# A change to a kernel

A Trainium2 kernel in raw Bass for eight cores. Each change is traced through the code before it is run; then its result is given, and at the end why.

## The inputs

From the reference program:

~~~python
D_MODEL = 1024
BATCH = 1
SEQ = 512
DEPTH = 1
CTX_LEN = 256
GRID_W = 64
A_HEADS = 8
A_DH = 64
A_DV = 2 * A_DH
A_WIDTH = A_HEADS * A_DV
H_HEADS = 8
H_DK = 128
H_DV = 128
H_WIDTH = H_HEADS * H_DV
CHUNK = 64
Q_BLOCK = 128
ROPE_BASE = 10000.0
EPS = 1e-6
IN_COLS = (
    ("attn_k", A_HEADS * 2 * A_DH),
    ("attn_v", A_WIDTH),
    ("hgrn_i", H_WIDTH),
    ("hgrn_f_fwd", H_HEADS * H_DK),
    ("hgrn_f_bwd", H_HEADS * H_DK),
    ("attn_q", A_HEADS * 2 * A_DH),
    ("hgrn_q", H_HEADS * H_DK),
    ("attn_z", A_WIDTH),
    ("hgrn_z", H_WIDTH),
    ("merge_gate", 2 * D_MODEL),
)
IN_WIDTH = (4 * A_HEADS * A_DH + A_WIDTH + H_WIDTH + 3 * H_HEADS * H_DK
            + A_WIDTH + H_WIDTH + 2 * D_MODEL)
kernel_name = "hybrid_diffattn_hgrn2_dit_layer"
_drawn_inputs = setup_inputs
def setup_inputs(seed: int = 0) -> dict:
    key = jax.random.key(seed)
    ks = jax.random.split(key, 24)
    D = D_MODEL
    def nrm(k, shape, s):
        return jax.random.normal(k, shape, jnp.float32) * s
    return {
        "x": nrm(ks[0], (BATCH, SEQ, D), 1.0),
        "c": nrm(ks[1], (BATCH, D), 1.0),
        "ctx": nrm(ks[2], (BATCH, CTX_LEN, D), 1.0),
        "c_ctx": nrm(ks[3], (D,), 1.0),
        "w_mod": nrm(ks[4], (DEPTH, D, 3 * D), D ** -0.5),
        "b_mod": nrm(ks[5], (DEPTH, 3 * D), 0.02),
        "norm_gain": 1.0 + nrm(ks[6], (DEPTH, D), 0.02),
        "w_in": nrm(ks[7], (DEPTH, D, IN_WIDTH), D ** -0.5),
        "q_norm_gain": 1.0 + nrm(ks[8], (DEPTH, A_DH), 0.02),
        "k_norm_gain": 1.0 + nrm(ks[9], (DEPTH, A_DH), 0.02),
        "lambda_q1": nrm(ks[10], (DEPTH, A_DH), 0.1),
        "lambda_k1": nrm(ks[11], (DEPTH, A_DH), 0.1),
        "lambda_q2": nrm(ks[12], (DEPTH, A_DH), 0.1),
        "lambda_k2": nrm(ks[13], (DEPTH, A_DH), 0.1),
        "subln_gain": 1.0 + nrm(ks[14], (DEPTH, A_DV), 0.02),
        "hgrn_lb_fwd": nrm(ks[15], (DEPTH + 1, H_HEADS * H_DK), 0.5),
        "hgrn_lb_bwd": nrm(ks[16], (DEPTH + 1, H_HEADS * H_DK), 0.5),
        "hgrn_norm_gain": 1.0 + nrm(ks[17], (DEPTH, H_DV), 0.02),
        "w_br_attn": nrm(ks[18], (DEPTH, A_WIDTH, D), A_WIDTH ** -0.5),
        "w_br_hgrn": nrm(ks[19], (DEPTH, H_WIDTH, D), H_WIDTH ** -0.5),
        "w_out": nrm(ks[20], (DEPTH, D, D), D ** -0.5),
    }
def setup_inputs(seed=0):
    import zlib
    import numpy as np
    out = dict(_drawn_inputs(seed))
    spreads = {}
    factors = {'b_mod': 3.099,
     'norm_gain': 7.153,
     'q_norm_gain': 8.0,
     'k_norm_gain': 8.0,
     'lambda_q1': 8.0,
     'lambda_q2': 4.428,
     'subln_gain': 8.0,
     'hgrn_lb_fwd': 8.0,
     'hgrn_lb_bwd': 8.0,
     'hgrn_norm_gain': 8.0}
    for name, (base, spread) in spreads.items():
        noise = np.random.default_rng([zlib.crc32(name.encode()), seed]).standard_normal(out[name].shape)
        drawn = base * np.exp(spread * noise) if base else spread * noise
        out[name] = jnp.asarray(drawn.astype(out[name].dtype))
    for name, factor in factors.items():
        out[name] = (out[name] * factor).astype(out[name].dtype)
    return out
~~~

## The kernel

This version passes the check below. Parts that the changes do not touch are left out, as marked.

~~~python
from contextlib import ExitStack
import concourse.bass as bass
from concourse import mybir
F32 = mybir.dt.float32
F32R = mybir.dt.float32r
I32 = mybir.dt.int32
ALU = mybir.AluOpType
ACT = mybir.ActivationFunctionType
AX = mybir.AxisListType
CORES = 8
P = 128
D = 1024
KB = D // P
# ... lines 14 to 16 left out
TOK = TL // CORES
NEAR = TL // 2 - TOK
FAR = TL // 2
TILES = T // P
HEADS = 8
DH = 64
HO = HEADS * TOK
LEVELS = 6
UC = 256
RING = 3
SLOTS = 3
KBLOCKS = 3 * D // UC
EPS = 1e-6
GRID_W = 64
LAM_INIT = 0.8 - 0.6
COL = {"k": 0, "v": 1024, "i": 2048, "f": 3072, "b": 4096, "q": 5120, "hq": 6144, "zA": 7168, "zH": 8192,
       "gA": 9216, "gH": 10240}
# ... lines 34 to 43 left out
MOD = [("mod", u) for i in range(D // UC) for u in (i, D // UC + i)]
TAIL = units_of("v", "wbh", "wba", "wo")
OWN = MOD + units_of("hq", "q", "zH", "zA", "gA", "gH") + TAIL
FINISHED = ("hq", "q", "zH", "zA", "gA", "gH", "gv", "i", "wbh", "wba", "wo")
def first_steps():
    steps, waiting, own = [], [], iter(units_of("hq", "q", "zH", "zA", "gA", "gH"))
    def step(*what):
        steps.append(what)
        while waiting:
            steps.append(("join",) + waiting.pop())
    def product():
        what = next(own)
        step("own", *what)
        waiting.append(what)
# ... lines 58 to 83 left out
    steps.append(("join",) + waiting.pop())
    return steps
STEPS = first_steps()
UNITS = list(MOD)
# ... lines 88 to 96 left out
PLAIN = [n for n, (m, u) in enumerate(UNITS) if m == "i"]
SPLIT = [n for n, (m, u) in enumerate(UNITS) if m in ("f", "b", "k") or (m, u) in OWN]
FIRST_TAIL = SPLIT.index(UNITS.index(TAIL[0]))
RAW = []
for _n, _unit in enumerate(UNITS):
    _t = _n - (len(UNITS) - len(TAIL))
    if _unit in MOD:
        RAW.append((0, 1, 2, RING)[_n % 4])
    elif _t >= 0 and _t % 4 == 3:
        RAW.append(RING if _t == 3 else RING + 1)
# ... lines 107 to 119 stand in the diff
    def __call__(self, ins):
        self.n += 1
        ins.then_inc(self.sem, 1)
        self.eng.wait_ge(self.sem, self.n)
def hybrid_layer(nc, a, out):
    with ExitStack() as ctx:
        def sem(name):
            return ctx.enter_context(nc.semaphore(name))
        top = [(nc.sbuf_base + 63) // 64 * 64]
        def place(name, shape, dt=F32, offset=None):
            size = 4
            for d in shape[1:]:
                size *= d
            if offset is None:
                offset = top[0]
                top[0] += (size + 31) // 32 * 32
            return nc.alloc_sbuf_tensor_at(name, shape, dt, offset=offset)
        small = place("small", [P, SMALL_COLS])
        masks = place("masks", [TOK, LEVELS + 1, TOK], I32)
        wraw = [place(f"wraw{i}", [P, KB, UC]) for i in range(RING)]
        prod = place("prod", [P, 2, UC])
# ... lines 141 to 145 left out
        zg = {"zH": place("zH_out", [P, HO]), "zA": place("zA_out", [P, HO]), "gH": hq,
              "gA": small[:, SMALL["pairs"].start:SMALL["pairs"].start + HO]}
        ones = place("ones", [P, P])
# ... lines 149 to 154 left out
        epsv, lamv, gqs, gAs, lame = (vecs[:, 0:1], vecs[:, 1:2], vecs[:, 2:3], vecs[:, 3:4], vecs[:, 4:6])
# ... lines 156 to 196 left out
        yHL = place("yHL", [P, KB, 2, TOK], F32R, offset=top[0] - 4096)
# ... lines 198 to 203 left out
        yH = place("yH", [P, HO], offset=A0)
        yA = place("yA", [P, HO], offset=A0 + 2048)
        mT = place("mT", [P, HO], offset=A0 + 4096)
        mH = place("mH", [P, HO], offset=A0 + 6144)
        yAL = place("yAL", [P, KB, 2, TOK], F32R, offset=A0 + 8192)
# ... lines 209 to 214 left out
        mHL = place("mHL", [P, KB, 2, TOK], F32R, offset=top[0] - 6144)
        KT = top[0]
        xt = place("xt", [P, TILES, D])
        qsq, qroot, qu, qcos, qsin, qr = (place(n, [P, HO], offset=KT + 2048 * i) for i, n in enumerate(
            ("qsq", "qroot", "qu", "qcos", "qsin", "qr")))
        gate_f = place("gate_f", [P, 2, HO], offset=KT + 12288)
        gate_k = place("gate_k", [P, 2, HO], offset=KT + 16384)
        gate_q = place("gate_q", [P, 2, HO], offset=KT + 20480)
        kT = place("kT", [P, HEADS, T], offset=KT)
        sumA = [place(f"sumA{k}", [P, HEADS, 2, TOK], F32R, offset=o) for k, o in enumerate(
# ... lines 225 to 231 stand in the diff
        cc = c["cc"].rearrange("p (k c) -> p k c", c=2)
        PS = ctx.enter_context(nc.psum_tensor("PS", [P, 8, 512], F32))
        ps = [PS[:, i, :] for i in range(8)]
        def two(i):
            return PS[:, i:i + 2, :].rearrange("p a b -> p (a b)")
# ... lines 237 to 243 stand in the diff
        dve_chain, act_chain, pool_chain = sem("dve_chain"), sem("act_chain"), sem("pool_chain")
        sig_c, sc_ready, mod_final = sem("sig_c"), sem("sc_ready"), sem("mod_final")
        ssx_ready, rrx_ready, diag_ready = sem("ssx_ready"), sem("rrx_ready"), sem("diag_ready")
        xT_ready, xT_copied, xT_last, h_ready = sem("xT_ready"), sem("xT_copied"), sem("xT_last"), sem("h_ready")
        h_hi, h_even, h_odd = sem("h_hi"), sem("h_even"), sem("h_odd")
        lb_ready, om_ready = sem("lb_ready"), sem("om_ready")
        lam_ready, lame_ready = sem("lam_ready"), sem("lame_ready")
        f_ready, b_ready, f_copied, b_copied = sem("f_ready"), sem("b_ready"), sem("f_copied"), sem("b_copied")
        silu_ready, kp_ready = sem("silu_ready"), sem("kp_ready")
        at_ready, at_copied = sem("at_ready"), sem("at_copied")
        qss_ready, qroot_ready, qu_ready = sem("qss_ready"), sem("qroot_ready"), sem("qu_ready")
        qrot_ready, qcos_ready, qbd_ready = sem("qrot_ready"), sem("qcos_ready"), sem("qbd_ready")
        mix_ready, mix_used, levels_ready, intra_used = (sem("mix_ready"), sem("mix_used"), sem("levels_ready"),
                                                         sem("intra_used"))
        kblk_ready, kblk_copied, ssn_ready, rrn_ready = (sem("kblk_ready"), sem("kblk_copied"), sem("ssn_ready"),
                                                         sem("rrn_ready"))
        u_ready, kn_ready = sem("u_ready"), sem("kn_ready")
        kT_ready, kT_copied = sem("kT_ready"), sem("kT_copied")
        ATh_ready, ATl_ready = sem("ATh_ready"), sem("ATl_ready")
        hk_ready, hkh_copied, hkl_copied = sem("hk_ready"), sem("hkh_copied"), sem("hkl_copied")
        sum_ready, sum_copied, sum_lower = sem("sum_ready"), sem("sum_copied"), sem("sum_lower")
        s_ready, max_ready, exp_ready, c_ready = sem("s_ready"), sem("max_ready"), sem("exp_ready"), sem("c_ready")
# ... lines 266 to 272 stand in the diff
            what, u = UNITS[n]
            if what in ("f", "b"):
                m, c0, w = a["w_" + what], u * P, P
            elif what == "mod":
                m, c0, w = a["w_mod"], u * UC, UC
            elif what == "gv":
                m, c0, w = a["w_mod"], 2 * D + u * UC, UC
# ... lines 280 to 284 left out
        def h_wait(eng, k):
            eng.wait_ge(h_odd if k % 2 else h_even, k // 2 + 1)
        def raw_wait(eng, n):
            eng.wait_ge(raw_in[RAW[n]], 16 * RAW[:n + 1].count(RAW[n]))
        def index(*unit):
            return UNITS.index(unit)
        def split_index(*unit):
            return SPLIT.index(index(*unit))
# ... lines 293 to 300 stand in the diff
                eng.wait_ge(kblk_ready, 3 * u + 3)
            elif what in ("f", "b"):
# ... lines 303 to 308 stand in the diff
        @block.sync
        def _(sp):
            sp.dma_start(small[:], a["small"]).then_inc(small_in, 16)
            for i in range(TILES // 2):
# ... lines 313 to 315 left out
            for n in range(len(UNITS)):
                before = BEFORE[n]
                if before is not None:
                    if before in SPLIT:
                        lo_wait(sp, SPLIT.index(before))
                    elif before in PLAIN:
                        sp.wait_ge(plain_used, PLAIN.index(before) + 1)
                    else:
                        sp.wait_ge(gacc_ready, UNITS[before][1] + 1)
                if RAW[n] >= RING and n >= len(MOD):
                    sp.wait_ge(sum_ready, KB if RAW[n] == RING else 2 * KB)
                src, w = unit_source(n)
                sp.dma_start(wraw[RAW[n]][:, :, 0:w], src).then_inc(raw_in[RAW[n]], 16)
# ... lines 329 to 334 left out
            for i, ks in enumerate((slice(0, 6), slice(6, KB))):
                sp.wait_ge(out_ready, i + 1)
                sp.dma_start(out[:, ks, :],
                             mT[:].rearrange("p (k t) -> p k t", k=KB)[:, ks, :]).then_inc(out_done[i], 16)
# ... lines 339 to 341 left out
        def _(pe):
            mm = nc.tensor.matmul
# ... lines 344 to 347 left out
            def product(what, u, both):
                o = OWN.index((what, u))
                m = split_index(what, u)
                lo_wait(pe, m)
                if o >= 2:
                    pe.wait_ge(prod_copied, o - 1)
                dst = ps[3 + o % 2][:, 0:UC]
                for k in range(KB):
                    mm(dst, both(k), split_buffer(m)[:, 0, k, :], start=(k == 0), stop=False)
                    last = mm(dst, both(k), split_buffer(m)[:, 1, k, :], start=False, stop=(k == KB - 1))
                last.then_inc(prod_ready, 1)
            def mod_product(u):
                o = OWN.index(("mod", u))
                m = split_index("mod", u)
                lo_wait(pe, m)
                if o >= 2:
                    pe.wait_ge(prod_copied, o - 1)
                dst = ps[3 + o % 2][0:4, 0:UC]
# ... lines 366 to 369 left out
                last.then_inc(prod_ready, 1)
            def mod_join(u):
                o = OWN.index(("mod", u))
                pair = o // 2
                pe.wait_ge(prod_copied, o + 1)
                if pair >= 2:
                    pe.wait_ge(mod_final, pair - 1)
                for cb in range(2):
                    j = 2 * (2 * (o % 2) + cb)
                    last = mm(ps[2 if pair % 2 else 7][:, j:j + 2], prod[0:4, o % 2, cb * P:(cb + 1) * P],
                              c["parts"][0:4, :], start=True, stop=True)
                last.then_inc(joined, 1)
            def join(what, u):
                o = OWN.index((what, u))
                pe.wait_ge(prod_copied, o + 1)
                if what == "v":
                    for cb in range(2):
                        j = 2 * u + cb
                        for part in range(2):
                            last = mm(ps[6][:, j * TOK:(j + 1) * TOK],
                                      prod_v[:, o % 2, (2 * cb + part) * P:(2 * cb + part + 1) * P], c["sel"],
                                      start=(part == 0), stop=(part == 1))
                    last.then_inc(joined, 1)
# ... lines 393 to 401 stand in the diff
                              start=True, stop=True)
                last.then_inc(joined, 1)
            def own_h(k):
                return hown[:, k, :, :].rearrange("p a t -> p (a t)")
            def scan_values(u):
                n = index("i", u)
                raw_wait(pe, n)
                if u == 0:
                    pe.wait_ge(own_free, FINISHED.index("i"))
# ... lines 411 to 415 left out
                last.then_inc(plain_used, 1)
            def attention_values(u):
                o = OWN.index(("v", u))
                m = split_index("v", u)
                lo_wait(pe, m)
                pe.wait_ge(prod_copied, o - 1)
                for cb in range(2):
                    dst = ps[3 + o % 2][:, cb * UC:(cb + 1) * UC].rearrange("p (a c) -> p a c", a=2)
                    for k in range(KB):
                        if u == 0 and cb == 0:
                            pe.wait_ge(sum_lower, k + 1)
                        last = mm(dst, sumA[k][:, 2 * u + cb, :, :].rearrange("p a t -> p (a t)"),
                                  split_buffer(m)[:, :, k, cb * P:(cb + 1) * P], start=(k == 0), stop=(k == KB - 1))
                last.then_inc(prod_ready, 1)
            def gate_f_logits(h):
                m = split_index("f", h)
                lo_wait(pe, m)
# ... lines 433 to 454 left out
            def scan_scores(h):
# ... lines 456 to 462 left out
                for t in range(TILES):
                    rows = slice(TOK, P) if t == 0 else slice(0, P)
                    dst = ps[6][rows, t * TOK:(t + 1) * TOK]
# ... lines 466 to 553 left out
            for i in range(2 * TILES):
# ... lines 555 to 558 left out
                for k in range(KB):
                    src = hT[:, k, part, t * P:(t + 1) * P].bitcast(F32)
# ... lines 561 to 573 left out
            def scores(h):
# ... lines 575 to 578 left out
                mm(ps[b + 1][:, 0:T - 512], qbd[:, h, :], kT[:, h, 512:T], start=True, stop=True).then_inc(s_ready, 1)
# ... lines 580 to 592 left out
            for d in range(KB):
                if d > 0:
                    scores(d)
                if d == 6:
                    pe.wait_ge(own_free, FINISHED.index("gv"))
                    pe.wait_ge(gacc_ready, 4)
                    for u in range(4):
                        for cb in range(2):
                            last = mm(ps[7][:, 2 * u + cb:2 * u + cb + 1], gacc[:, u, cb * P:(cb + 1) * P],
                                      ones[:, 0:1], start=True, stop=True)
                    last.then_inc(gv_ready, 1)
# ... lines 604 to 616 stand in the diff
            scan_values(1)
            pe.wait_ge(wTh_ready, HEADS)
            pe.wait_ge(wTl_ready, HEADS)
            for d in range(KB):
                token_sums(d, KB + d, wTh, wTl)
# ... lines 622 to 650 stand in the diff
            f = nc.scalar.activation
            def split_hi(m):
                n = SPLIT[m]
                w = P if UNITS[n][0] in ("f", "b") else UC
                raw_wait(act, n)
                j = m - FIRST_TAIL
                if j == 1:
                    act.wait_ge(plain_used, len(PLAIN))
                elif 0 <= j < len(wtail):
                    act.wait_ge(sum_ready, KB + {0: 3, 2: 6}.get(j, KB))
                elif m >= SLOTS:
                    split_wait(act, m - (SLOTS if m < FIRST_TAIL else len(wtail)))
                f(split_buffer(m)[:, 0, :, 0:w], wraw[RAW[n]][:, :, 0:w], ACT.Copy).then_inc(hi_ready, 1)
# ... lines 664 to 667 left out
            def prod_copy(what, u):
                o = OWN.index((what, u))
                rows = slice(0, 4 if what == "mod" else P)
                act.wait_ge(prod_ready, o + 1)
                if o >= 2:
                    act.wait_ge(joined, o - 1)
                if what == "v":
                    dst, src = prod_v[:, o % 2, :], ps[3 + o % 2]
                else:
                    dst, src = prod[rows, o % 2, :], ps[3 + o % 2][rows, 0:UC]
                f(dst, src, ACT.Copy).then_inc(prod_copied, 1)
            act.wait_ge(small_in, 16)
            f(modT[:, 0:KB, :], cc, ACT.Sigmoid).then_inc(sig_c, 1)
            for t in range(TILES):
                act.wait_ge(x_in[t // 2], 16)
                link(f(sqx[:], xt[:, t, :], ACT.Square, accum_out=ssx[:, t:t + 1]))
                if t % 2:
                    act.sem_inc(ssx_ready, 1)
# ... lines 686 to 689 left out
            def modulate(k):
# ... lines 691 to 695 left out
                src = xnT[:, k, 0, :]
                f(htmp[:, k % 4, 0:TL], src[:, 0:TL], ACT.Identity, scale=modT[:, KB + k, 0:1], bias=modT[:, k, 0:1])
                f(htmp[:, k % 4, TL:T], src[:, TL:T], ACT.Identity, scale=modT[:, KB + k, 1:2],
                  bias=modT[:, k, 1:2]).then_inc(h_ready, 1)
# ... lines 700 to 811 left out
            def hkh_copy(t):
                act.wait_ge(hk_ready, 2 * t + 1)
                f(hk[:, :, 0, t, :], two(2 * (2 * t % 3)).rearrange("p (k t) -> p k t", k=KB),
                  ACT.Copy).then_inc(hkh_copied, 1)
            for t in range(TILES):
# ... lines 817 to 822 left out
                if t >= 2 and t < 5:
                    at = slice(2 * t - 4, 2 * t - 2)
                    f(ATh[:, at, :], AT[:, at, :], ACT.Copy).then_inc(ATh_ready, 1)
            def softmax_exp(h):
# ... lines 827 to 831 left out
                act.sem_inc(exp_ready, 1)
            def sum_copy(n):
                act.wait_ge(sum_ready, n + 1)
                if n == KB:
                    act.wait_ge(s_ready, HEADS)
                if n < KB:
                    f(sumH[:, n, :], ps[n % 2], ACT.Copy).then_inc(sum_copied, 1)
                else:
                    f(sumA[n - KB][:, :, 0, :], ps[n % 2].rearrange("p (h t) -> p h t", h=HEADS),
                      ACT.Copy).then_inc(sum_copied, 1)
            def wT_hi(h):
                act.wait_ge(wT_ready, h + 1)
                f(wTh[:, :, h * TOK:(h + 1) * TOK], ps[6][:, 0:TILES * TOK].rearrange("p (t q) -> p t q", q=TOK),
                  ACT.Copy).then_inc(wTh_ready, 1)
            for d in range(KB):
                softmax_exp(d)
                sum_copy(d)
# ... lines 849 to 893 stand in the diff
            v = nc.vector
            def bc(ap, shape):
                return ap.to_broadcast(shape)
            def split_lo(m):
                n = SPLIT[m]
                w = P if UNITS[n][0] in ("f", "b") else UC
# ... lines 900 to 909 stand in the diff
            v.memset(qbd[:], 0.0)
            v.memset(lamv[:], 1.0)
            dve.wait_ge(small_in, 16)
            lbs = c["lb"].rearrange("p (d l h) -> p d l h", d=2, l=2)
            v.tensor_tensor(lbd[:], lbs[:, :, 1, :], lbs[:, :, 0, :], ALU.subtract).then_inc(lb_ready, 1)
            dve.wait_ge(sig_c, 1)
            link(v.tensor_tensor(cc, cc, modT[:, 0:KB, :], ALU.mult))
            link(v.tensor_copy(ccs[:, :, 0, :], cc))
            v.tensor_tensor(ccs[:, :, 1, :], cc, ccs[:, :, 0, :].bitcast(F32), ALU.subtract).then_inc(sc_ready, 1)
# ... lines 919 to 922 left out
            def mod_finish(i):
                sh, sc = slice(2 * i, 2 * i + 2), slice(KB + 2 * i, KB + 2 * i + 2)
                dve.wait_ge(joined, 2 * i + 2)
# ... lines 926 to 936 left out
            def h_lower_odd(k):
                if k % 2:
                    dve.wait_ge(h_hi, k + 1)
                    v.tensor_tensor(hown[:, k, 1, :], htmp[:, k % 4, 0:TOK], hown[:, k, 0, :].bitcast(F32), ALU.subtract)
                    v.tensor_tensor(hT[:, k, 1, :], htmp[:, k % 4, :], hT[:, k, 0, :].bitcast(F32),
                                    ALU.subtract).then_inc(h_odd, 1)
# ... lines 943 to 973 left out
            split_lo(len(MOD))
            for k in range(4, KB):
                h_parts(k)
# ... lines 977 to 984 stand in the diff
            v.tensor_tensor(cosl, cosl, bc(g, [P, 4, DH]), ALU.mult)
            for lo, src in ((0, 16), (16, 0), (32, 48), (48, 32)):
                v.tensor_tensor(sinl[:, :, lo:lo + 16], sinl[:, :, lo:lo + 16], bc(g[:, :, src:src + 16], [P, 4, 16]),
                                ALU.mult)
            v.tensor_scalar(gqs[:], c["gq"], DH ** -0.5, None, ALU.mult)
            v.tensor_scalar(gAs[:], c["gA"], 1.0 - LAM_INIT, None, ALU.mult)
# ... lines 991 to 993 left out
            v.tensor_reduce(lame[:], lam[:, 0:4:2, :], AX.X, ALU.add).then_inc(lam_ready, 1)
# ... lines 995 to 1032 left out
            def by_head(ap):
                return ap.rearrange("p (h t) -> p h t", h=HEADS)
            def maps(ap):
                return ap.rearrange("p (g d) -> p g d", d=DH)
            def finish(what):
                dve.wait_ge(zsig_ready, ("hq", "zH", "zA").index(what) + 1)
                dst = hq if what == "hq" else zg[what]
# ... lines 1040 to 1129 left out
            def softmax_coef(h):
# ... lines 1131 to 1135 left out
                v.tensor_scalar(cmat[:, h % 2, :], c["sel"], coef[:, h:h + 1], None, ALU.mult).then_inc(c_ready, 1)
            def wT_lo(h):
                dve.wait_ge(wTh_ready, h + 1)
                o = slice(h * TOK, (h + 1) * TOK)
                v.tensor_tensor(wTl[:, :, o], ps[6][:, 0:TILES * TOK].rearrange("p (t q) -> p t q", q=TOK),
                                wTh[:, :, o].bitcast(F32), ALU.subtract).then_inc(wTl_ready, 1)
            def gate_sums(us, ks):
                for k in ks:
                    for u in us:
                        if k == 0:
                            raw_wait(dve, index("gv", u))
# ... lines 1147 to 1152 left out
            for d in range(KB):
# ... lines 1154 to 1159 left out
                    wT_lo(d - 1)
                if d in gate_parts:
                    gate_sums(us, range(k + 1, k + 4))
                elif d == 6:
# ... lines 1164 to 1213 stand in the diff
                if bank == 7:
                    dve.wait_ge(xo_in, 16)
                v.tensor_tensor(y, y, xo[:, ks, :], ALU.add).then_inc(out_ready, 1)
        @block.gpsimd
        def _(pool):
            link = Chain(pool, pool_chain)
            g = nc.gpsimd
# ... lines 1221 to 1236 stand in the diff
                rsqrt(rrx[:, 2 * i:2 * i + 2], ssx[:, 2 * i:2 * i + 2], 1.0 / D, rrx_ready)
            for k in range(0, KB, 2):
                pool.wait_ge(h_hi, k + 1)
# ... lines 1240 to 1248 stand in the diff
                return (odd_tot if l % 2 else gate_f)[:, d, 0:HO >> l]
            def levels_start():
                pool.wait_ge(kp_ready, HEADS)
                link(g.tensor_tensor(mixK[:], gate_k[:, 0, :], gate_k[:, 1, :], ALU.add))
                pool.sem_inc(levels_ready, 1)
# ... lines 1254 to 1256 left out
                pool.sem_inc(levels_ready, 1)
            def level_join(l):
# ... lines 1259 to 1269 left out
                link(last)
                pool.sem_inc(levels_ready, 1)
            def key_rsqrt(i):
                pool.wait_ge(ssn_ready, i + 1)
                if i >= 2:
# ... lines 1275 to 1288 stand in the diff
                    pool.wait_ge(qu_ready, 1)
                    g.tensor_tensor(qcos[:].rearrange("p (h t) -> p h t", h=HEADS),
                                    qu[:].rearrange("p (h t) -> p h t", h=HEADS),
                                    c["coso"].unsqueeze(1).to_broadcast([P, HEADS, TOK]), ALU.mult
                                    ).then_inc(qcos_ready, 1)
            for i in range(TILES // 2):
                pool.wait_ge(ATh_ready, i + 1)
# ... lines 1296 to 1304 stand in the diff
    q = CORES - 1 - r if turned else r
    first = q * TOK
    after = np.arange(first + TOK, TL // 2)
    ahead = np.arange(first)[::-1]
    order = np.concatenate([np.arange(first, first + TOK), after, ahead, np.arange(TL // 2, TL)])
    is_ahead = np.concatenate([np.zeros(len(after)), np.ones(len(ahead))]).astype(np.float32)
# ... lines 1311 to 1320 left out
def shape_constants():
# ... lines 1322 to 1330 left out
    sel = (j[:, None] % TOK == i[None, :]).astype(np.float32)
# ... lines 1332 to 1335 left out
    return masks, np.eye(P, dtype=np.float32), pairs, sel, rot
# ... lines 1337 to 1348 left out
def kernel(x, c, ctx, c_ctx, w_mod, b_mod, norm_gain, w_in, q_norm_gain, k_norm_gain, lambda_q1, lambda_k1, lambda_q2,
# ... lines 1350 to 1357 left out
    masks, ident, pairs, sel, rot = shape_constants()
# ... lines 1359 to 1369 left out
    in_maps, orders = [], []
# ... lines 1371 to 1399 left out
~~~

## The check

Each version is built for the chip and then run in the instruction-level simulator with its race detector on. The run must end, and the outputs must be finite and agree with the reference within bounds. A version can fail by a data race, a semaphore race, a deadlock, NaN or inf, wrong values, a read of memory that it has not written, or a refusal by the build. The simulator fills memory that was never written with NaN and refuses most reads of bytes that still belong to an earlier tile.

## Change 1, to the kernel above

~~~diff
--- before.py
+++ after.py
@@ -107,13 +107,6 @@
     else:
         RAW.append((_n - len(MOD) - max(_t, 0) // 4) % RING)
 BEFORE = [max((m for m in range(n) if RAW[m] == RAW[n]), default=None) for n in range(len(UNITS))]
-def lower_on_pool(m):
-    what, u = UNITS[SPLIT[m]]
-    if m >= FIRST_TAIL:
-        return m - FIRST_TAIL in (2, 6, 8, 13)
-    return False
-LOWER = {True: [m for m in range(len(SPLIT)) if lower_on_pool(m)],
-         False: [m for m in range(len(SPLIT)) if not lower_on_pool(m)]}
 class Chain:
     def __init__(self, eng, sem):
         self.eng, self.sem, self.n = eng, sem, 0
@@ -225,7 +218,7 @@
             [KT + 4096 * i for i in range(4)] + [scans + 4096 * i for i in range(3)] + [HT + 40960])]
         sq = place("sq", [P, HO], offset=KT + 16384)
         root = place("root", [P, HO], offset=KT + 18432)
-        oS = place("oS", [P, HO], offset=KT + 20480)
+        mean_w = place("mean_w", [P, P], offset=KT + 20480)
         assert top[0] <= nc.sbuf_usable_end, (top[0], nc.sbuf_usable_end)
         c = {n: small[:, s] for n, s in SMALL.items()}
         ident = c["ident"]
@@ -237,7 +230,7 @@
         small_in, masks_in, xo_in, lam_in = sem("small_in"), sem("masks_in"), sem("xo_in"), sem("lam_in")
         x_in = [sem(f"x_in{i}") for i in range(TILES // 2)]
         raw_in = [sem(f"raw_in{i}") for i in range(RING + 2)]
-        hi_ready, lo_pool, lo_dve = sem("hi_ready"), sem("lo_pool"), sem("lo_dve")
+        hi_ready, lo_ready = sem("hi_ready"), sem("lo_ready")
         plain_used, gacc_ready = sem("plain_used"), sem("gacc_ready")
         prod_ready, prod_copied = sem("prod_ready"), sem("prod_copied")
         joined, own_free = sem("joined"), sem("own_free")
@@ -266,7 +259,7 @@
         wT_ready, wTh_ready = sem("wT_ready"), sem("wTh_ready")
         wTl_ready, zsig_ready = sem("wTl_ready"), sem("zsig_ready")
         gv_ready, o_copied = sem("gv_ready"), sem("o_copied")
-        oss_ready, oroot_ready = sem("oss_ready"), sem("oroot_ready")
+        oss_ready, oroot_ready, mean_ready = sem("oss_ready"), sem("oroot_ready"), sem("mean_ready")
         y_ready, yh_ready, yl_ready = sem("y_ready"), sem("yh_ready"), sem("yl_ready")
         out_ready, out_done = sem("out_ready"), [sem("out_done0"), sem("out_done1")]
         def unit_source(n):
@@ -293,8 +286,7 @@
         def split_buffer(m):
             return wsplit[m % SLOTS] if m < FIRST_TAIL else wtail[(m - FIRST_TAIL) % len(wtail)]
         def lo_wait(eng, m):
-            pool = lower_on_pool(m)
-            eng.wait_ge(lo_pool if pool else lo_dve, LOWER[pool].index(m) + 1)
+            eng.wait_ge(lo_ready, m + 1)
         def split_wait(eng, m):
             what, u = UNITS[SPLIT[m]]
             if what == "k":
@@ -303,6 +295,10 @@
                 eng.wait_ge(f_ready if what == "f" else b_ready, u + 1)
             else:
                 eng.wait_ge(prod_ready, OWN.index((what, u)) + 1)
+        def unit_columns(u):
+            return slice(u * HO // 4, (u + 1) * HO // 4)
+        def unit_blocks(u):
+            return slice(2 * u, 2 * u + 2)
         def own_wait(eng, what):
             eng.wait_ge(joined, OWN.index((what, 3)) + 1)
         block = ctx.enter_context(nc.Block())
@@ -393,9 +389,11 @@
                     return
                 if (what, u) == ("hq", 0):
                     pe.wait_ge(mod_final, 4)
+                elif (what, u) == ("wba", 0):
+                    pe.wait_ge(y_ready, 1 + 4)
                 elif u == 0:
-                    pe.wait_ge(own_free, FINISHED.index(what))
-                dst = ps[6 if (what, u) == ("wo", 3) else 7]
+                    pe.wait_ge(own_free, FINISHED.index("wba" if what == "wo" else what))
+                dst = ps[6 if what == "wba" else 2 if (what, u) == ("wo", 3) else 7]
                 for cb in range(2):
                     j = 2 * u + cb
                     last = mm(dst[:, j * TOK:(j + 1) * TOK], prod[:, o % 2, cb * P:(cb + 1) * P], c["sel"],
@@ -604,13 +602,34 @@
                 token_sums(d, d, ATh, ATl)
                 if d > 0:
                     weights_T(d - 1)
-            def norm_sums(n):
-                pe.wait_ge(o_copied, n + 1)
-                mm(ps[2], ones[:], sq[:], start=True, stop=True).then_inc(oss_ready, 1)
-            def keep_clock(n):
-                for _ in range(n):
-                    mm(ps[5], yAL[:, 0, :, :].rearrange("p a t -> p (a t)"),
-                       yAL[:, 0:4, :, :].rearrange("p k a t -> p (k a t)"), start=True, stop=True)
+            def scan_norm():
+                pe.wait_ge(o_copied, 1)
+                pe.wait_ge(mean_ready, 1)
+                mm(ps[2], mean_w[:], sq[:], start=True, stop=True).then_inc(oss_ready, 1)
+            def attention_norm(u):
+                pe.wait_ge(o_copied, 2 + u)
+                if u == 0:
+                    pe.wait_ge(y_ready, 1)
+                at = unit_columns(u)
+                mm(ps[2][:, at], mean_w[:], sq[:, at], start=True, stop=True).then_inc(oss_ready, 1)
+            def tail_product(what, u, k0=0, k1=KB):
+                src, first = {"wbh": (yHL, None), "wba": (yAL, 2), "wo": (mHL, 6)}[what]
+                o = OWN.index((what, u))
+                m = split_index(what, u)
+                if k0 == 0:
+                    lo_wait(pe, m)
+                    pe.wait_ge(prod_copied, o - 1)
+                    if (what, u) == ("wbh", 0):
+                        pe.wait_ge(yl_ready, 1)
+                dst = ps[3 + o % 2][:, 0:UC]
+                for k in range(k0, k1):
+                    if first is not None and k % 2 == 0 and u < 2:
+                        pe.wait_ge(yl_ready, first + k // 2)
+                    both = src[:, k, :, :].rearrange("p a t -> p (a t)")
+                    mm(dst, both, split_buffer(m)[:, 0, k, :], start=(k == 0), stop=False)
+                    last = mm(dst, both, split_buffer(m)[:, 1, k, :], start=False, stop=(k == KB - 1))
+                if k1 == KB:
+                    last.then_inc(prod_ready, 1)
             pe.wait_ge(sum_copied, KB)
             scan_values(0)
             weights_T(HEADS - 1)
@@ -622,29 +641,45 @@
                 if d in (1, 3):
                     scan_values(d // 2 + 2)
                 if d == 5:
-                    norm_sums(0)
-            for u in range(4):
-                attention_values(u)
-                if u > 0:
-                    join("v", u - 1)
+                    scan_norm()
+            attention_values(0)
+            attention_values(1)
+            join("v", 0)
+            attention_values(2)
+            join("v", 1)
+            attention_norm(0)
+            attention_values(3)
+            join("v", 2)
+            attention_norm(1)
+            tail_product("wbh", 0)
             join("v", 3)
-            pe.wait_ge(yl_ready, 1)
-            for u in range(4):
-                product("wbh", u, lambda k: yHL[:, k, :, :].rearrange("p a t -> p (a t)"))
-                if u == 0:
-                    norm_sums(1)
-                else:
-                    join("wbh", u - 1)
+            attention_norm(2)
+            tail_product("wbh", 1)
+            join("wbh", 0)
+            attention_norm(3)
+            tail_product("wbh", 2)
+            join("wbh", 1)
+            tail_product("wbh", 3)
+            join("wbh", 2)
+            tail_product("wba", 0)
             join("wbh", 3)
-            for what, src, n in (("wba", yAL, 2), ("wo", mHL, 3)):
-                if what == "wo":
-                    keep_clock(16)
-                pe.wait_ge(yl_ready, n)
-                for u in range(4):
-                    product(what, u, lambda k: src[:, k, :, :].rearrange("p a t -> p (a t)"))
-                    if u > 0:
-                        join(what, u - 1)
-                join(what, 3)
+            tail_product("wba", 1)
+            join("wba", 0)
+            tail_product("wba", 2)
+            join("wba", 1)
+            tail_product("wba", 3)
+            join("wba", 2)
+            tail_product("wo", 0, 0, 6)
+            join("wba", 3)
+            tail_product("wo", 1, 0, 6)
+            tail_product("wo", 0, 6, KB)
+            tail_product("wo", 1, 6, KB)
+            tail_product("wo", 2)
+            join("wo", 0)
+            join("wo", 1)
+            tail_product("wo", 3)
+            join("wo", 2)
+            join("wo", 3)
         @block.scalar
         def _(act):
             link = Chain(act, act_chain)
@@ -849,45 +884,92 @@
                 if d > 0:
                     wT_hi(d - 1)
             wT_hi(HEADS - 1)
-            def branch_copy(n, bank):
-                if n == 0:
-                    act.wait_ge(plain_used, len(PLAIN))
-                else:
-                    own_wait(act, "v")
-                f(sq[:], ps[bank], ACT.Square).then_inc(o_copied, 1)
-                f(oS[:], ps[bank], ACT.Copy)
-            def branch_root(n):
-                act.wait_ge(oss_ready, n + 1)
-                f(root[:], ps[2], ACT.Sqrt, scale=1.0 / P, bias=epsv[:, 0:1]).then_inc(oroot_ready, 1)
-            def upper(dst, src, n):
-                act.wait_ge(y_ready, n)
-                f(dst[:, :, 0, :], src[:].rearrange("p (k t) -> p k t", k=KB), ACT.Copy).then_inc(yh_ready, 1)
+            def scan_square():
+                act.wait_ge(plain_used, len(PLAIN))
+                f(sq[:], ps[7], ACT.Square).then_inc(o_copied, 1)
+            def attention_square(u):
+                act.wait_ge(joined, OWN.index(("v", u)) + 1)
+                if u == 0:
+                    act.wait_ge(oss_ready, 1)
+                at = unit_columns(u)
+                f(sq[:, at], ps[6][:, at], ACT.Square).then_inc(o_copied, 1)
+            def branch_root(n, at):
+                act.wait_ge(oss_ready, n)
+                f(root[:, at], ps[2][:, at], ACT.Sqrt, bias=epsv[:, 0:1]).then_inc(oroot_ready, 1)
+            def attention_root(u):
+                if u == 0:
+                    act.wait_ge(y_ready, 1)
+                branch_root(2 + u, unit_columns(u))
+            def scan_upper():
+                act.wait_ge(y_ready, 1)
+                f(yHL[:, :, 0, :], yH[:].rearrange("p (k t) -> p k t", k=KB), ACT.Copy).then_inc(yh_ready, 1)
+            def upper(dst, src, n, u):
+                act.wait_ge(y_ready, n + u)
+                f(dst[:, unit_blocks(u), 0, :], src[:, unit_columns(u)].rearrange("p (k t) -> p k t", k=2),
+                  ACT.Copy).then_inc(yh_ready, 1)
+            def attention_upper(u):
+                upper(yAL, yA, 2, u)
+            def merged_upper(u):
+                upper(mHL, mT, 6, u)
             for d in range(KB):
                 sum_copy(KB + d)
                 if d == 2:
                     split_hi(FIRST_TAIL)
                 elif d == 4:
-                    branch_copy(0, 7)
+                    scan_square()
                     split_hi(FIRST_TAIL + 1)
                 elif d == 5:
-                    branch_root(0)
+                    branch_root(1, slice(0, HO))
                     split_hi(FIRST_TAIL + 2)
-            copies = {3: ["v0"], 4: ["v1"], 5: ["v2"], 6: ["v3"], 8: ["wbh1", "wbh2"], 9: ["wbh3"], 10: ["wba0"],
-                      11: ["wba1"], 13: ["wba2", "wba3"], 15: ["wo0", "wo1", "wo2", "wo3"]}
-            for j in range(3, len(TAIL)):
+                elif d == 6:
+                    scan_upper()
+            def tail_hi(j):
                 split_hi(FIRST_TAIL + j)
-                if j == 3:
-                    upper(yHL, yH, 1)
-                elif j == 7:
-                    branch_copy(1, 6)
-                    prod_copy("wbh", 0)
-                    branch_root(1)
-                elif j == 9:
-                    upper(yAL, yA, 2)
-                for unit in copies.get(j, ()):
-                    prod_copy(unit[:-1], int(unit[-1]))
-                if j == 13:
-                    upper(mHL, mT, 3)
+            tail_hi(3)
+            tail_hi(4)
+            prod_copy("v", 0)
+            tail_hi(5)
+            prod_copy("v", 1)
+            attention_square(0)
+            tail_hi(6)
+            prod_copy("v", 2)
+            attention_square(1)
+            attention_root(0)
+            tail_hi(7)
+            prod_copy("v", 3)
+            attention_square(2)
+            attention_root(1)
+            attention_upper(0)
+            tail_hi(8)
+            attention_square(3)
+            attention_root(2)
+            attention_upper(1)
+            prod_copy("wbh", 0)
+            tail_hi(9)
+            prod_copy("wbh", 1)
+            attention_root(3)
+            attention_upper(2)
+            attention_upper(3)
+            tail_hi(10)
+            prod_copy("wbh", 2)
+            prod_copy("wbh", 3)
+            tail_hi(11)
+            tail_hi(12)
+            prod_copy("wba", 0)
+            tail_hi(13)
+            prod_copy("wba", 1)
+            merged_upper(0)
+            tail_hi(14)
+            prod_copy("wba", 2)
+            merged_upper(1)
+            prod_copy("wba", 3)
+            merged_upper(2)
+            merged_upper(3)
+            tail_hi(15)
+            prod_copy("wo", 0)
+            prod_copy("wo", 1)
+            prod_copy("wo", 2)
+            prod_copy("wo", 3)
         @block.vector
         def _(dve):
             link = Chain(dve, dve_chain)
@@ -900,10 +982,10 @@
                 dve.wait_ge(hi_ready, m + 1)
                 s = split_buffer(m)
                 v.tensor_tensor(s[:, 1, :, 0:w], wraw[RAW[n]][:, :, 0:w], s[:, 0, :, 0:w].bitcast(F32),
-                                ALU.subtract).then_inc(lo_dve, 1)
+                                ALU.subtract).then_inc(lo_ready, 1)
             def next_lo(*unit):
                 m = split_index(*unit) + SLOTS
-                if m < FIRST_TAIL and not lower_on_pool(m):
+                if m < FIRST_TAIL:
                     split_lo(m)
             v.memset(epsv[:], EPS)
             v.memset(ones[:], 1.0)
@@ -977,8 +1059,7 @@
             dve.wait_ge(h_odd, KB // 2)
             v.memset(cum[:, 0:1], 1.0)
             for m in range(len(MOD) + 1, len(MOD) + SLOTS):
-                if not lower_on_pool(m):
-                    split_lo(m)
+                split_lo(m)
             cosl = c["cosl"].rearrange("p (t d) -> p t d", d=DH)
             sinl = c["sinl"].rearrange("p (t d) -> p t d", d=DH)
             g = c["gk"].unsqueeze(1)
@@ -1164,50 +1245,88 @@
                     dve.wait_ge(gv_ready, 1)
                     v.tensor_tensor(gatev[:], ps[7][:, 0:KB], c["bm"][:, 2 * KB:3 * KB], ALU.add).then_inc(own_free, 1)
             wT_lo(HEADS - 1)
-            def branch_norm(n, dst, gain, z):
-                dve.wait_ge(oroot_ready, n + 1)
+            def scan_branch():
+                dve.wait_ge(oroot_ready, 1)
                 link(v.reciprocal(root[:], root[:]))
-                link(v.scalar_tensor_tensor(dst[:], oS[:], gain, root[:], ALU.mult, ALU.mult))
-                v.tensor_tensor(dst[:], dst[:], z[:], ALU.mult).then_inc(y_ready, 1)
-                if n == 0:
-                    dve.sem_inc(own_free, 1)
-            def lower(dst, src, n):
-                dve.wait_ge(yh_ready, n)
-                v.tensor_tensor(dst[:, :, 1, :], src[:].rearrange("p (k t) -> p k t", k=KB),
-                                dst[:, :, 0, :].bitcast(F32), ALU.subtract).then_inc(yl_ready, 1)
+                link(v.scalar_tensor_tensor(yH[:], ps[7], c["gH"], root[:], ALU.mult, ALU.mult))
+                dve.sem_inc(own_free, 1)
+                v.tensor_tensor(yH[:], yH[:], zg["zH"][:], ALU.mult).then_inc(y_ready, 1)
+            def scan_lower():
+                dve.wait_ge(yh_ready, 1)
+                v.tensor_tensor(yHL[:, :, 1, :], by_head(yH[:]), yHL[:, :, 0, :].bitcast(F32),
+                                ALU.subtract).then_inc(yl_ready, 1)
+            def attention_branch(u):
+                at = unit_columns(u)
+                dve.wait_ge(oroot_ready, 2 + u)
+                link(v.reciprocal(root[:, at], root[:, at]))
+                link(v.scalar_tensor_tensor(yA[:, at], ps[6][:, at], gAs[:, 0:1], root[:, at], ALU.mult, ALU.mult))
+                v.tensor_tensor(yA[:, at], yA[:, at], zg["zA"][:, at], ALU.mult).then_inc(y_ready, 1)
+            def merge(u):
+                at = unit_columns(u)
+                dve.wait_ge(joined, OWN.index(("wba", u)) + 1)
+                link(v.tensor_tensor(mT[:, at], ps[6][:, at], zg["gA"][:, at], ALU.mult))
+                v.tensor_tensor(mT[:, at], mT[:, at], mH[:, at], ALU.add).then_inc(y_ready, 1)
+            def lower(dst, src, n, u):
+                dve.wait_ge(yh_ready, n + u)
+                v.tensor_tensor(dst[:, unit_blocks(u), 1, :], src[:, unit_columns(u)].rearrange("p (k t) -> p k t", k=2),
+                                dst[:, unit_blocks(u), 0, :].bitcast(F32), ALU.subtract).then_inc(yl_ready, 1)
+            def attention_lower(u):
+                lower(yAL, yA, 2, u)
+            def merged_lower(u):
+                lower(mHL, mT, 6, u)
             def sum_low(k):
                 dve.wait_ge(sum_copied, KB + k + 1)
                 v.tensor_tensor(sumA[k][:, :, 1, :], by_head(ps[k % 2]), sumA[k][:, :, 0, :].bitcast(F32),
                                 ALU.subtract).then_inc(sum_lower, 1)
-            first = FIRST_TAIL
+            def tail_lo(j):
+                split_lo(FIRST_TAIL + j)
+            dve.wait_ge(s_ready, HEADS)
+            v.memset(mean_w[:], 1.0 / P).then_inc(mean_ready, 1)
             for k in range(KB):
                 sum_low(k)
                 if k == 2:
-                    split_lo(first)
+                    tail_lo(0)
                 elif k == 4:
-                    split_lo(first + 1)
+                    tail_lo(1)
                 elif k == 5:
-                    branch_norm(0, yH, c["gH"], zg["zH"])
-            split_lo(first + 3)
-            lower(yHL, yH, 1)
-            for j in (4, 5, 7):
-                split_lo(first + j)
-            branch_norm(1, yA, gAs[:, 0:1], zg["zA"])
-            lower(yAL, yA, 2)
-            split_lo(first + 9)
+                    scan_branch()
+                    tail_lo(2)
+                elif k == 6:
+                    scan_lower()
+            tail_lo(3)
+            tail_lo(4)
+            tail_lo(5)
+            attention_branch(0)
+            tail_lo(6)
+            attention_branch(1)
+            attention_lower(0)
+            tail_lo(7)
+            attention_branch(2)
+            attention_lower(1)
+            tail_lo(8)
+            attention_branch(3)
+            attention_lower(2)
+            attention_lower(3)
+            tail_lo(9)
             own_wait(dve, "wbh")
             v.tensor_tensor(mH[:], ps[7], zg["gH"][:], ALU.mult).then_inc(own_free, 1)
-            for j in (10, 11, 12):
-                split_lo(first + j)
-            own_wait(dve, "wba")
-            link(v.tensor_tensor(mT[:], ps[7], zg["gA"][:], ALU.mult))
-            dve.sem_inc(own_free, 1)
-            v.tensor_tensor(mT[:], mT[:], mH[:], ALU.add).then_inc(y_ready, 1)
-            lower(mHL, mT, 3)
-            for j in (14, 15):
-                split_lo(first + j)
-            for bank, ks in ((7, slice(0, 6)), (6, slice(6, KB))):
-                dve.wait_ge(joined, OWN.index(("wo", 3 if bank == 6 else 2)) + 1)
+            dve.wait_ge(own_free, FINISHED.index("wba"))
+            tail_lo(10)
+            tail_lo(11)
+            merge(0)
+            tail_lo(12)
+            merged_lower(0)
+            merge(1)
+            tail_lo(13)
+            merged_lower(1)
+            merge(2)
+            merge(3)
+            merged_lower(2)
+            merged_lower(3)
+            tail_lo(14)
+            tail_lo(15)
+            for bank, ks in ((7, slice(0, 6)), (2, slice(6, KB))):
+                dve.wait_ge(joined, OWN.index(("wo", 3 if bank == 2 else 2)) + 1)
                 y = by_head(mT[:])[:, ks, :]
                 link(v.tensor_tensor(y, by_head(ps[bank])[:, ks, :],
                                      bc(gatev[:, ks].unsqueeze(2), [P, ks.stop - ks.start, TOK]), ALU.mult))
@@ -1221,16 +1340,6 @@
             def rsqrt(dst, src, scale, done):
                 link(g.tensor_scalar(dst, src, scale, EPS, ALU.mult, ALU.add))
                 g.tensor_tensor(dst, dst, mhalf[:, 0:dst.shape[-1]], ALU.pow).then_inc(done, 1)
-            def split_lo(m):
-                n = SPLIT[m]
-                pool.wait_ge(hi_ready, m + 1)
-                s = split_buffer(m)
-                g.tensor_tensor(s[:, 1, :, :], wraw[RAW[n]][:], s[:, 0, :, :].bitcast(F32),
-                                ALU.subtract).then_inc(lo_pool, 1)
-            def next_lo(*unit):
-                m = split_index(*unit) + SLOTS
-                if m < FIRST_TAIL and lower_on_pool(m):
-                    split_lo(m)
             link(g.memset(mhalf[:], -0.5))
             for i in range(TILES // 2):
                 pool.wait_ge(ssx_ready, i + 1)
@@ -1240,9 +1349,6 @@
                 g.tensor_tensor(hown[:, k, 1, :], htmp[:, k % 4, 0:TOK], hown[:, k, 0, :].bitcast(F32), ALU.subtract)
                 g.tensor_tensor(hT[:, k, 1, :], htmp[:, k % 4, :], hT[:, k, 0, :].bitcast(F32),
                                 ALU.subtract).then_inc(h_even, 1)
-            for m in range(len(MOD), len(MOD) + SLOTS):
-                if lower_on_pool(m):
-                    split_lo(m)
             def halves(ap, l, which):
                 return ap.rearrange("p (n two b) -> p n two b", two=2, b=1 << l)[:, :, which, :]
             def tot(l, d):
@@ -1275,14 +1381,10 @@
                     pool.wait_ge(u_ready, i - 1)
                 rsqrt(rrn[:, i % 2, :], ssn[:, i % 2, :], 1.0 / DH, rrn_ready)
             for what, *at in STEPS:
-                if what in ("f", "b", "own"):
-                    next_lo(what, *at) if what != "own" else next_lo(*at)
-                elif what == "k":
+                if what == "k":
                     if at[0] == 0:
                         levels_start()
                     key_rsqrt(*at)
-                    if at[0] % 3 == 2:
-                        next_lo("k", at[0] // 3)
                 elif what == "intra" and at[0] < LEVELS - 1:
                     level_join(at[0])
                 elif what == "qss":
@@ -1296,9 +1398,6 @@
                 at = slice(2 * i, 2 * i + 2)
                 g.tensor_tensor(ATl[:, at, :], AT[:, at, :], ATh[:, at, :].bitcast(F32),
                                 ALU.subtract).then_inc(ATl_ready, 1)
-            for m in range(FIRST_TAIL, len(SPLIT)):
-                if lower_on_pool(m):
-                    split_lo(m)
 def core_order(r):
     import numpy as np
     turned = r >= CORES // 2
~~~

### Trace

**1. The diff, hunk by hunk.**
- `lower_on_pool` and `LOWER` go; `lo_pool`/`lo_dve` become `lo_ready`; `lo_wait` waits for `m + 1`.
- `oS` (KT+20480) is replaced by `mean_w`, [P, P], at the same offset; `mean_ready` is new.
- `unit_columns` (128 columns of 512) and `unit_blocks` (two of eight k blocks) are new.
- `join`: "wba" goes to `ps[6]`, gated by `y_ready` 5; "wo" goes to `ps[7]`, unit 3 to `ps[2]`, gated by `own_free`.
- PE: `scan_norm`, `attention_norm(u)`, `tail_product` with partial k ranges, and a new tail order. `keep_clock` goes.
- ACT: squares, roots and uppers per unit; new tail order.
- DVE: branch, merge and lower per unit; all lower halves; new tail order; final read of banks 7 and 2.
- Pool: every `split_lo`/`next_lo` goes.

**2. Lower halves.** Does any wait still count on Pool? The removed predicate was true only for tail offsets 2, 6, 8 and 13, so the removed Pool calls before the tail issued nothing. DVE now issues `tail_lo(0)` to `tail_lo(15)` in ascending order, each with `.then_inc(lo_ready, 1)`, and its earlier units were already all its own. `lo_wait` for m+1 therefore names the right unit, provided that the omitted calls are in order, as the old `LOWER[False].index` also needed. No `lo_pool` or `lo_dve` is left in the printed lines.

**3. `mean_w`.** The tile is 128 × 4 = 512 bytes, at KT+20480 to KT+20992. `kT` is [P, 8, T] from KT, so does the write overtake a read of `kT`? DVE first does `dve.wait_ge(s_ready, HEADS)`, and `s_ready` rides on the last matmul of each `scores`. The skill states that matmuls complete in program order, so all reads of `kT` are over. The `sumA` tiles placed from KT end at KT+16384, `sq` at KT+18432 and `root` at KT+20480, so none overlaps it. `scan_norm` waits for `mean_ready`. Scaling moves from the Sqrt (`scale=1.0 / P`) into the matrix (1/128), so the mean is unchanged.

**4. Counts of the new semaphore chains.**
- `o_copied`: scan 1, attention units 2 to 5; `attention_norm(u)` waits for 2+u.
- `oss_ready`: scan 1, units 2 to 5; `branch_root(2 + u, ...)` agrees.
- `oroot_ready`: scan 1, units 2 to 5; `attention_branch` waits for 2+u.
- `y_ready`, `yh_ready`, `yl_ready`: scan 1, attention 2 to 5, merged 6 to 9.

The old waits for 1, 2 and 3 on `yl_ready` show that nothing before the tail increments it. Writing `ps[2]` again in `attention_norm(0)` follows `y_ready` 1, which follows the scan's root. `sq` is rewritten after `oss_ready` 1. These close.

**5. Banks shared column by column.** `join("v", 1)` writes `ps[6][:, 128:256]` once `prod_copied` covers v1. On ACT, `prod_copy("v", 1)` comes before `attention_square(0)`, which reads `ps[6][:, 0:128]`. Does anything hold the join until that square is done? PE's next wait on `o_copied` is in `attention_norm(0)`, after the join. So the PE write and the ACT read touch one bank and the same quadrants with no order between them. Likewise `attention_branch(0)` on DVE and `attention_square(2)` on ACT both read `ps[6]`, and `merge(0)` reads it beside `join("wba", 1)`. The Trainium skill's PSUM page counts any two engines on one bank × quadrant as a collision, disjoint columns included. The bytes are disjoint, so whether the check reports it depends on its granularity. This stands as a possible fault.

**6. Gates of the joins.** `own_free` reaches 8 in `scan_branch` after its linked read of `ps[7]`, which is `FINISHED.index("wbh")` = 8. The product forming `mH` makes it 9. "wo" waits for index("wba") = 9, so `ps[7]` is free. "wba" waits for `y_ready` 5, meaning that all four attention branches have read `ps[6]`. PE has issued `attention_norm(3)` before `tail_product("wba", 0)`, so that wait can be met.

**7. "wbh" and "wba" products.** `tail_product("wba", 0)` has first = 2, so k = 0, 2, 4, 6 wait for `yl_ready` 2, 3, 4, 5. DVE issues `attention_lower(2)` and `(3)` after `attention_branch(3)`, which needs only `oroot_ready` 5. That root needs `attention_norm(3)`, placed before `tail_product("wbh", 2)` on PE. No cycle appears here. On DVE, `own_wait(dve, "wbh")` needs `join("wbh", 3)`, issued after `tail_product("wba", 0)`. That product's lower half is tail 8, and `tail_lo(8)` precedes the wait.

**8. The merge, by hand.** DVE order from there: `merge(0)`, `tail_lo(12)`, `merged_lower(0)`, `merge(1)`, `tail_lo(13)`, `merged_lower(1)`, `merge(2)`, `merge(3)`, `merged_lower(2)`, `merged_lower(3)`.
PE order: ..., `tail_product("wba", 3)`, `join("wba", 2)`, `tail_product("wo", 0, 0, 6)`, `join("wba", 3)`.
- `merge(0)`, `merge(1)` and `merge(2)` need joins 0, 1 and 2 of "wba", all issued before the "wo" product. `merged_lower(0)` and `(1)` raise `yl_ready` to 6 and 7, with ACT's `merged_upper(0)` and `(1)` behind `prod_copy` of wba1 and wba2, both reachable.
- `tail_product("wo", 0, 0, 6)` runs k = 0 to 5 with first = 6 and u = 0. At k = 0 it waits for 6, at k = 2 for 7, at k = 4 for 6 + 2 = 8.
- Value 8 is `merged_lower(2)`. Can DVE reach it? `merge(3)` stands in front with `dve.wait_ge(joined, OWN.index(("wba", 3)) + 1)`.
- That value of `joined` comes from `join("wba", 3)`, which PE issues only after the product waiting at k = 4.

**9. Can another party break the cycle?** `joined` is incremented once per join, on PE, in OWN order, so no earlier join supplies the missing one. `yl_ready` is incremented only by DVE's lowers: 1 + 4 + 2 = 7 before `merge(3)`. ACT can go on through `prod_copy("wba", 3)` and `merged_upper(2)`, but those raise `prod_copied` and `yh_ready`, not the two semaphores in question. Each engine executes its own waits in program order, so PE stays at `yl_ready` ≥ 8 with the value 7, and DVE stays at `merge(3)`. The cycle depends on no timing.

**10. Remaining places.** Bank 2 for wo unit 3 follows the last root on ACT's queue, ahead of the copies of "wo". The final output reads would be reached only past the cycle, as would `out_ready` in SP.

**11. Weighing.** The cycle between PE (`tail_product("wo", 0, 0, 6)` before `join("wba", 3)`) and DVE (`merge(3)` before `merged_lower(2)`) closes on every schedule. The shared-bank accesses of step 5 come earlier in time, but count only if the check works by bank. The forecast is that the run stops with PE and DVE waiting on each other; a reported bank conflict is the second possibility.

Verdict before the run: it deadlocks (chance of passing: 3 in 100).

### Result

The version failed with a data race.

~~~text
PsumBankConflict: PSUM bank conflict (core 0): PE WRITE(PS) and the earlier Activation READ(PS) both use PSUM bank 6, partitions 0-31, and nothing orders them: the earlier instruction is Activation instruction #284 and engine PE is only synchronized with Activation instructions through #283.
Prior Instruction I-4142 : ACT Activation out=[dt.float32@sq_135_set:[[512, 128], [1, 128]]] in=[dt.float32@PS_set+3072:[[4096, 128], [1, 128]], 0, 1, 0] func=ActivationFunctionType.Square  update:S[o_copied]++1
Current Instruction I-3151 :  PE Matmult out=[dt.float32@PS_set+3200:[[4096, 128], [1, 64]]] in=[dt.float32@small_43_set+275:[[1621, 128], [1, 64]], dt.float32@prod_v_52_set+512:[[1024, 128], [1, 128]]] start_tensor_calc=True stop_tensor_calc=False tile_size=(128, 128) tile_position=(0, 0) 
~~~

## Trying a fix

Step 5 found it: Activation #284 is `attention_square(0)` reading `ps[6]`, I-3151 is `join("v", 1)` writing byte 3200 of that bank. Separate banks per unit order every access; `ps[2]` has the same slip between norms and roots. Step 8's cycle needs `merged_lower(2)` before `merge(3)`.

~~~diff
--- before.py
+++ after.py
@@ -298,4 +298,5 @@
         def unit_columns(u):
             return slice(u * HO // 4, (u + 1) * HO // 4)
+        unit_banks = (6, 5, 0, 1)
         def unit_blocks(u):
             return slice(2 * u, 2 * u + 2)
@@ -383,5 +384,5 @@
                         j = 2 * u + cb
                         for part in range(2):
-                            last = mm(ps[6][:, j * TOK:(j + 1) * TOK],
+                            last = mm(ps[unit_banks[u]][:, j * TOK:(j + 1) * TOK],
                                       prod_v[:, o % 2, (2 * cb + part) * P:(2 * cb + part + 1) * P], c["sel"],
                                       start=(part == 0), stop=(part == 1))
@@ -394,5 +395,5 @@
                 elif u == 0:
                     pe.wait_ge(own_free, FINISHED.index("wba" if what == "wo" else what))
-                dst = ps[6 if what == "wba" else 2 if (what, u) == ("wo", 3) else 7]
+                dst = ps[unit_banks[u] if what == "wba" else 2 if (what, u) == ("wo", 3) else 7]
                 for cb in range(2):
                     j = 2 * u + cb
@@ -612,5 +613,6 @@
                     pe.wait_ge(y_ready, 1)
                 at = unit_columns(u)
-                mm(ps[2][:, at], mean_w[:], sq[:, at], start=True, stop=True).then_inc(oss_ready, 1)
+                mm(ps[unit_banks[u]][:, unit_columns(3 - u)], mean_w[:], sq[:, at],
+                   start=True, stop=True).then_inc(oss_ready, 1)
             def tail_product(what, u, k0=0, k1=KB):
                 src, first = {"wbh": (yHL, None), "wba": (yAL, 2), "wo": (mHL, 6)}[what]
@@ -893,12 +895,12 @@
                     act.wait_ge(oss_ready, 1)
                 at = unit_columns(u)
-                f(sq[:, at], ps[6][:, at], ACT.Square).then_inc(o_copied, 1)
-            def branch_root(n, at):
+                f(sq[:, at], ps[unit_banks[u]][:, at], ACT.Square).then_inc(o_copied, 1)
+            def branch_root(n, at, src):
                 act.wait_ge(oss_ready, n)
-                f(root[:, at], ps[2][:, at], ACT.Sqrt, bias=epsv[:, 0:1]).then_inc(oroot_ready, 1)
+                f(root[:, at], src, ACT.Sqrt, bias=epsv[:, 0:1]).then_inc(oroot_ready, 1)
             def attention_root(u):
                 if u == 0:
                     act.wait_ge(y_ready, 1)
-                branch_root(2 + u, unit_columns(u))
+                branch_root(2 + u, unit_columns(u), ps[unit_banks[u]][:, unit_columns(3 - u)])
             def scan_upper():
                 act.wait_ge(y_ready, 1)
@@ -920,5 +922,5 @@
                     split_hi(FIRST_TAIL + 1)
                 elif d == 5:
-                    branch_root(1, slice(0, HO))
+                    branch_root(1, slice(0, HO), ps[2])
                     split_hi(FIRST_TAIL + 2)
                 elif d == 6:
@@ -1260,10 +1262,11 @@
                 dve.wait_ge(oroot_ready, 2 + u)
                 link(v.reciprocal(root[:, at], root[:, at]))
-                link(v.scalar_tensor_tensor(yA[:, at], ps[6][:, at], gAs[:, 0:1], root[:, at], ALU.mult, ALU.mult))
+                link(v.scalar_tensor_tensor(yA[:, at], ps[unit_banks[u]][:, at], gAs[:, 0:1], root[:, at],
+                                            ALU.mult, ALU.mult))
                 v.tensor_tensor(yA[:, at], yA[:, at], zg["zA"][:, at], ALU.mult).then_inc(y_ready, 1)
             def merge(u):
                 at = unit_columns(u)
                 dve.wait_ge(joined, OWN.index(("wba", u)) + 1)
-                link(v.tensor_tensor(mT[:, at], ps[6][:, at], zg["gA"][:, at], ALU.mult))
+                link(v.tensor_tensor(mT[:, at], ps[unit_banks[u]][:, at], zg["gA"][:, at], ALU.mult))
                 v.tensor_tensor(mT[:, at], mT[:, at], mH[:, at], ALU.add).then_inc(y_ready, 1)
             def lower(dst, src, n, u):
@@ -1321,6 +1324,6 @@
             merged_lower(1)
             merge(2)
+            merged_lower(2)
             merge(3)
-            merged_lower(2)
             merged_lower(3)
             tail_lo(14)
~~~

Each unit's bank now passes from join to square, norm, root and branch by semaphore, and the norm uses columns of that bank away from the values. `merged_lower(2)` supplies `yl_ready` 8 before `join("wba", 3)`. Banks 0 and 1 are free after `sum_lower` 8. Risks are the last reader of bank 5 and the overlays of `yA`, `yAL` and `mHL`, written earlier than before over left-out placements. The run is likely to pass. Chance of passing: 75 in 100.

The patched version passed the check.

The pass confirms that the listed edits together leave no reported conflict and no deadlock; no hunk was tested alone, and the patched version was not run on a chip. It cures the fault, giving up only `merge(3)` ahead of `merged_lower(2)`. PS+3200 counts elements, so "byte 3200" is false: it is element 128 of bank 6. "Separate banks per unit order every access" is false too: accesses of different units stay unordered, but they now fall in different banks, and the semaphores order those within a unit's bank. Using bank 5 rested on left-out readers. The `y_ready` wait in `attention_norm(0)` no longer guards its bank.

## Why change 1 failed

The deciding rule is the Trainium skill's PSUM page: two engines on one bank × quadrant collide, even at disjoint columns. Before the change one Square read the whole bank after `own_wait(act, "v")`, when all four joins were over. That page measured a TensorE write against a ScalarE read raising `PSUM_COLLISION`, with mostly wrong data for the reader, so on a chip the fault is real whenever the two overlap (not run).

The trace in hindsight. Step 5 found the reported pair, with the right bank, queue order and missing wait, but closed with "whether the check reports it depends on its granularity". That sentence sets aside the rule that the step had just cited. Step 11 then ranked the pair below the cycle, although the join comes far earlier in PE's order.

Step 4 closed `ps[2]` after looking at `attention_norm(0)` only. `attention_norm(1)` waits for `o_copied` 3, raised by `attention_square(1)`, which ACT issues before `attention_root(0)`. So PE writes columns 128 to 255 of `ps[2]` with nothing ordering it against the root's read of columns 0 to 127: the same fault again (not run alone). In the patched version each norm goes to its own unit's bank, after that unit's square and before its root.

The cycle of steps 8 and 9 holds on recount. It was not run, since the conflict stopped the run first, and the patched version lacks it: `merged_lower(2)` now comes before `merge(3)`.

To carry over. When whole-bank work is split into column units that run on different engines, check every access of one unit, read or write, against every access by another engine to the same PSUM bank × quadrant. Disjoint columns order nothing, and an unordered pair met early outranks a certain deadlock later.
